# A change to a kernel

A Trainium2 kernel in Tile. Each change is traced through the code before it is run; then its result is given, and at the end why.

## The inputs

From the reference program:

~~~python
D_MODEL = 1024
BATCH = 1
SEQ = 256
DEPTH = 2
CTX_LEN = 256
GRID_W = 64
HEAD_DIM = 64
N_Q_HEADS = 4
N_KV_HEADS = 2
Q_PER_KV = N_Q_HEADS // N_KV_HEADS
Q_W = N_Q_HEADS * HEAD_DIM
KV_W = N_KV_HEADS * HEAD_DIM
FOURIER_GROUPS = 4
FOURIER_GROUP_W = 64
F_W = FOURIER_GROUPS * FOURIER_GROUP_W
N_BRANCH = 4
BRANCH_W = 256
IN_W = 3 * (Q_W + 2 * KV_W) + F_W + N_BRANCH * D_MODEL
Q_BLOCK = 128
WINDOW = 128
NA_KH_MAX = 8
NA_KW = 16
ROPE_THETA = 10000.0
N_EXPERTS = 16
EXPERT_FF = 1024
EC_CAPACITY = 2
N_MOD = 6
DN_ALPHA = (2 * DEPTH) ** 0.25
DN_BETA = (8 * DEPTH) ** -0.25
LN_EPS = 1e-6
RMS_EPS = 1e-6
NEG_INF = -1e30
kernel_name = "hybrid_gated_mixers_ec_moe_dit"
_drawn_inputs = setup_inputs
def setup_inputs(seed: int = 0) -> dict:
    key = jax.random.key(seed)
    ks = jax.random.split(key, 22)
    L, D, E, F = DEPTH, D_MODEL, N_EXPERTS, EXPERT_FF
    def nrm(k, shape, s):
        return jax.random.normal(k, shape, jnp.float32) * s
    return {
        "x": nrm(ks[0], (BATCH, SEQ, D), 1.0),
        "c": nrm(ks[1], (BATCH, D), 1.0),
        "ctx": nrm(ks[2], (BATCH, CTX_LEN, D), 1.0),
        "c_ctx": nrm(ks[3], (D,), 1.0),
        "w_mod": nrm(ks[4], (L, D, N_MOD * D), 0.5 * D ** -0.5),
        "b_mod": nrm(ks[5], (L, N_MOD * D), 0.02),
        "w_in": nrm(ks[6], (L, D, IN_W), D ** -0.5),
        "qk_gain": 1.0 + nrm(ks[7], (L, 2, HEAD_DIM), 0.1),
        "sink_logit": nrm(ks[8], (L, N_Q_HEADS), 0.5),
        "na_rpb": nrm(ks[9], (L, N_Q_HEADS, 2 * NA_KH_MAX - 1, 2 * NA_KW - 1), 0.5),
        "w_branch": nrm(ks[10], (L, N_BRANCH, BRANCH_W, D), DN_BETA * BRANCH_W ** -0.5),
        "w_out": nrm(ks[11], (L, D, D), DN_BETA * D ** -0.5),
        "ln1_g": 1.0 + nrm(ks[12], (L, D), 0.1),
        "ln1_b": nrm(ks[13], (L, D), 0.02),
        "w_router": nrm(ks[14], (L, D, E), D ** -0.5),
        "w_gate": nrm(ks[15], (L, E, D, F), D ** -0.5),
        "w_up": nrm(ks[16], (L, E, D, F), D ** -0.5),
        "w_down": nrm(ks[17], (L, E, F, D), DN_BETA * F ** -0.5),
        "ln2_g": 1.0 + nrm(ks[18], (L, D), 0.1),
        "ln2_b": nrm(ks[19], (L, D), 0.02),
    }
def setup_inputs(seed=0):
    import zlib
    import numpy as np
    out = dict(_drawn_inputs(seed))
    spreads = {}
    factors = {'ctx': 8.0,
     'c_ctx': 4.642,
     'b_mod': 8.0,
     'qk_gain': 8.0,
     'sink_logit': 171.72,
     'na_rpb': 8.0}
    for name, (base, spread) in spreads.items():
        noise = np.random.default_rng([zlib.crc32(name.encode()), seed]).standard_normal(out[name].shape)
        drawn = base * np.exp(spread * noise) if base else spread * noise
        out[name] = __import__('jax').numpy.asarray(drawn.astype(out[name].dtype))
    for name, factor in factors.items():
        out[name] = (out[name] * factor).astype(out[name].dtype)
    return out
~~~

## The kernel

This version passes the check below. Parts that the changes do not touch are left out, as marked.

~~~python
import math
from collections import deque
from contextlib import ExitStack
import concourse.bass as bass
import concourse.tile as tile
from concourse import mybir
from concourse._compat import with_exitstack
F32 = mybir.dt.float32
F32R = mybir.dt.float32r
AF = mybir.ActivationFunctionType
OP = mybir.AluOpType
AX = mybir.AxisListType.X
PSUM = bass.MemoryType.PSUM
D = 1024
S = 256
L = 2
NE = 16
CAP = 32
FF = 1024
NA = 2 * 8 - 1
NB = 2 * 16 - 1
ALPHA = (2 * L) ** 0.25
EPS = 1e-6
GATE0 = 1792
MIX = {"a": (0, 512), "f": (512, 256), "c": (768, 512), "d": (1280, 512)}
BR = {"a": 0, "f": 1, "c": 2, "d": 3}
# ... lines 27 to 33 stand in the diff
def constants():
    import numpy as np
    f4 = np.float32
    p = np.arange(128)
    blocks = {}
    tok = np.arange(S)
# ... lines 40 to 42 left out
    ch = np.arange(64)
# ... lines 44 to 50 left out
    blocks["cc"], blocks["sc"] = cc, sc
    inv = f4(10000.0) ** (-np.arange(0, 32, 2, dtype=f4) / f4(32))
    cos, sin = np.zeros((S, 64)), np.zeros((S, 64))
    for half, pos in enumerate((tok // 64, tok % 64)):
        a = (pos.astype(f4)[:, None] * inv).astype(np.float64)
        cos[:, half * 32:half * 32 + 32] = np.concatenate([np.cos(a), np.cos(a)], 1)
# ... lines 57 to 64 stand in the diff
    ok = (kc[None, :] >= c0[:128, None]) & (kc[None, :] < c0[:128, None] + 16)
    blocks["nam"] = np.where(ok, 0.0, -1e30)
# ... lines 67 to 72 stand in the diff
    return out, np.eye(128, dtype=f4)
@with_exitstack
def trunk(ctx: ExitStack, tc: tile.TileContext, x, c, ctx_in, c_ctx, w_mod, b_mod, w_in, qk_gain,
          sink_logit, na_rpb, w_branch, w_out, ln1_g, ln1_b, w_router, w_gate, w_up, w_down,
          ln2_g, ln2_b, consts, ident_in, out):
    nc = tc.nc
    V, A, G, T = nc.vector, nc.scalar, nc.gpsimd, nc.tensor
    ctx.enter_context(tc.manual_schedule(engines={mybir.EngineType.SP, mybir.EngineType.Pool}))
# ... lines 81 to 93 stand in the diff
        return pool.tile(shape, dt, name="st", tag="st", bufs=12)
    def ps_mm(shape=(128, 512)):
        return psum.tile(list(shape), F32, name="mm", tag="mm", bufs=4)
    def ps_t(shape=(128, 512)):
        return psum.tile(list(shape), F32, name="pt", tag="pt", bufs=2)
    def ps_s():
        return psum.tile([128, 2, 512], F32, name="ps", tag="ps", bufs=1)
    def bcast_row(ap, n):
        return bass.AP(tensor=ap.tensor, offset=ap.offset, ap=[[0, 128], [1, n]])
    ident = one.tile([128, 128], F32, name="ident")
    A.dma_start(ident, ident_in)
    csrc = one.tile([16, 128], F32, name="csrc")
# ... lines 106 to 111 stand in the diff
    cs_t = const("cs").rearrange("p (t n) -> p t n", t=2)
    cos_t = const("cos").rearrange("p (t n) -> p t n", t=2)
    sin_t = const("sin").rearrange("p (t n) -> p t n", t=2)
    win_t = const("win").rearrange("p (t n) -> p t n", t=2)
    ones = one.tile([128, 128], F32, name="ones")
    V.memset(ones, 1.0)
    neg_half = one.tile([128, 8], F32, name="nhalf")
# ... lines 119 to 128 stand in the diff
    V.memset(affp, 0.0)
# ... lines 130 to 141 stand in the diff
    def silu_c():
        e = t2([16, 128])
        A.activation(e, csrc, AF.Exp, scale=-1.0)
        V.tensor_scalar(e, e, 1.0, None, op0=OP.add)
        V.reciprocal(e, e)
        V.tensor_mul(e, e, csrc)
        p = ps_t([128, 2, 8])
# ... lines 149 to 155 stand in the diff
            def go(t, hf=hf):
                nc.sync.dma_start(t, w_mod[l, hf * 512:hf * 512 + 512, ch * 512:ch * 512 + 512]
# ... lines 158 to 183 stand in the diff
        return modT[l][:, 2 * m + kt // 4, kt % 4, j:j + 1]
    gbc = {}
    def g_bcast(l, m, j):
# ... lines 187 to 197 stand in the diff
        c0, n = MIX[m]
        res = []
        if m == "f":
            def go(t):
                nc.sync.dma_start(t, w_in[l, :, c0:c0 + n].rearrange("(k p) n -> p k n", p=128))
            return [(("in", l, m, 0), [128, 8, 256], go)]
        for hf in range(2):
# ... lines 205 to 209 left out
    def gate_raw(l, i, dp):
        c0 = GATE0 + i * D + dp * 256
# ... lines 212 to 223 left out
    def ex_raw(l, e, kind, q):
        w = {"g": w_gate, "u": w_up, "d": w_down}[kind]
        def go(t):
            nc.sync.dma_start(t, w[l, e, q * 256:q * 256 + 256, :].rearrange("(k p) n -> p k n", p=128))
        return (("ex", l, e, kind, q), [128, 2, D], go)
    events = []
    def ev(fn, raws=(), lead=None):
        events.append((fn, list(raws)))
    split_done = {}
    def split(key):
        src = RAW[key]
        shape = [128, src.shape[1], src.shape[2]]
        hi, lo = w8(shape, F32R), w8(shape, F32R)
        A.activation(hi, src, AF.Copy)
        V.tensor_tensor(lo, src, hi.bitcast(F32), op=OP.subtract)
        split_done[key] = (hi, lo)
    st_ = {}
    def layer(l):
        last = l == L - 1
        NT = 2 if last else 4
        NTOK = NT * 128
        hs = st_.get("h")
        loc = {}
# ... lines 247 to 249 left out
        def ut(kt):
# ... lines 251 to 257 left out
            A.activation(u[:, 256:512], p[:, 2:4].rearrange("p t n -> p (t n)"), AF.Identity,
                         scale=mod_scalar(l, 1, kt, 1), bias=mod_scalar(l, 0, kt, 1))
# ... lines 260 to 266 left out
        def small_loads():
            g6 = one.tile([128, 6, 64], F32, name="g6", tag="g6")
            gq = pool.tile([128, 2, 64], F32, name="gq", tag="gq")
            G.dma_start(gq, bass.AP(tensor=qk_gain.tensor, offset=qk_gain.offset + l * 128, ap=[[0, 128], [1, 128]]))
            V.tensor_copy(g6[:, 0:4], gq[:, 0:1].to_broadcast([128, 4, 64]))
            V.tensor_copy(g6[:, 4:6], gq[:, 1:2].to_broadcast([128, 2, 64]))
            loc["g6"] = g6
            snk = pool.tile([128, 2, 4], F32, name="snk", tag="snk")
# ... lines 275 to 296 stand in the diff
            nts = 4 if (not last or m != "f") else 2
            for t in range(nts):
                a = 256 if last and t >= 2 else 0
                if kp == 0:
                    acc[m, t] = ps_mm([128, n - a])
                p = acc[m, t]
                for kt in (2 * kp, 2 * kp + 1):
                    key = ("in", l, m, 0 if m == "f" else kt // 4)
# ... lines 305 to 310 left out
                if kp == 3:
                    if m == "f":
                        if t == 0:
                            loc["g"] = b4([128, 4, 256])
                        A.activation(loc["g"][:, t], p, AF.Copy)
                    else:
                        xt = t2([128, 512])
                        A.activation(xt[:, a:512], p, AF.Copy)
# ... lines 319 to 325 stand in the diff
            cb = cos_t[:, t].unsqueeze(1).to_broadcast([128, nh, 64])
            s4 = src.rearrange("p h (f b d) -> p h f b d", f=2, b=2)
            b4_ = b.rearrange("p h (f b d) -> p h f b d", f=2, b=2)
            sn = sin_t[:, t].rearrange("p (f b d) -> p f b d", f=2, b=2)
# ... lines 330 to 334 left out
        def post_vec(m, t):
# ... lines 336 to 344 left out
            src = xv
            if m == "a":
# ... lines 347 to 355 left out
                src = xn
# ... lines 357 to 368 left out
        def post_tr(m, t):
# ... lines 370 to 375 left out
            if has_q:
                A.activation(qT[:, :, t * 128:t * 128 + 128], p[:, 0:2], AF.Copy)
            V.tensor_copy(kT[:, :, t * 128:t * 128 + 128], p[:, 2:4])
        br = {}
        def br_alloc(m):
            br[BR[m]] = b4([128, 2, 512])
        def scores(m, u):
# ... lines 383 to 389 stand in the diff
                    q0 = hh * 64
                    T.matmul(s[:, hh], qT[q0:q0 + 64, kv, t * 128:t * 128 + 128], kT[q0:q0 + 64, kv, 0:512],
                             start=True, stop=True)
# ... lines 393 to 403 stand in the diff
                                    op=OP.add)
                sv = s
                snk = loc["snk"][:, :, 2 * kv:2 * kv + 2]
            else:
                _, t = u
                for kv in range(2):
# ... lines 410 to 428 left out
            else:
                dst = nm[:, 0:ng] if ng == 2 else nm[:, 0:4].rearrange("p (h k) -> p h k", h=2)
# ... lines 431 to 435 left out
            if m == "c":
# ... lines 437 to 440 left out
                A.activation(es[:, 0:ng], es[:, 0:ng], AF.Exp)
                V.tensor_tensor(rs[:, 0:ng], rs[:, 0:ng], es[:, 0:ng], op=OP.add)
            V.reciprocal(rs[:, 0:ng], rs[:, 0:ng])
            for n, (hh, a, b, _h) in enumerate(groups):
                V.tensor_scalar(P[:, hh, a:b], P[:, hh, a:b], rs[:, n:n + 1], None, op0=OP.mult)
            loc["P", m, u] = P
# ... lines 447 to 453 stand in the diff
                        kt = 2 * a + k2
                        for hh in range(2):
                            T.transpose(p[:, k2, hh], P[:, hh, kt * 128:kt * 128 + 128], ident)
# ... lines 457 to 463 stand in the diff
                        for hh in range(2):
                            a = kv * 256 + kt * 128
                            T.transpose(p[:, kv, hh], P[:, hh, a:a + 128], ident)
                    dst = pt[:, kt]
                    (A.activation(dst, p, AF.Copy) if kt else V.tensor_copy(dst, p))
            loc["pt", m, u] = pt
        def pv(m, u):
            pt = loc["pt", m, u]
            b = br[BR[m]]
            if u[0] == "lat":
                _, t, kv = u
# ... lines 475 to 480 left out
            else:
                _, t = u
# ... lines 483 to 510 left out
        mg = {}
        def gate_mm(i, dt):
# ... lines 513 to 520 left out
            loc["gp"] = p
        def prod_mm(i, dt):
            wb = RAW["wb", l, i]
            p = ps_mm([128, NTOK])
            for k in range(2):
                T.matmul(p, wb[:, k, dt * 128:dt * 128 + 128], br[i][:, k, 0:NTOK], start=k == 0, stop=k == 1)
# ... lines 527 to 541 stand in the diff
            hi, lo = w8([128, 4, 512], F32R), w8([128, 4, 512], F32R)
            loc["mh", hf], loc["ml", hf] = hi, lo
# ... lines 544 to 551 stand in the diff
                h = b4([128, D])
                src = (x[0] if t < 2 else ctx_in[0])
                nc.sync.dma_start(h, src[(t % 2) * 128:(t % 2) * 128 + 128, :])
# ... lines 555 to 561 stand in the diff
        def y_mm(n, t):
            p = ps_mm()
            k = 0
            for kt in range(8):
                hi, lo = split_done["wo", l, n, kt // 4]
# ... lines 567 to 590 left out
        NS = NT // 2
        def router():
# ... lines 593 to 606 left out
            nm, e, sm = st([128, 4]), t2([128, 4, NE]), st([128, 4])
# ... lines 608 to 617 left out
        def choose():
# ... lines 619 to 629 left out
            for t in range(2):
                T.transpose(p[:, t], cur[:, t * 128:t * 128 + 128], ident[0:64, 0:64])
            mk = t2([128, 2, 64])
            V.tensor_copy(mk, p)
            p = ps_t([128, 2, 64])
            T.matmul(p[:, 0], const("tri"), mk[:, 0], start=True, stop=True)
            T.matmul(p[:, 1], ones, mk[:, 0], start=True, stop=False)
# ... lines 637 to 643 stand in the diff
                                    mk[:, t, s * 32:s * 32 + NE].unsqueeze(2).to_broadcast([128, NE, 32]),
                                    const("iota").unsqueeze(1).to_broadcast([128, NE, 32]), op=OP.is_equal)
# ... lines 646 to 652 stand in the diff
                    kt = 2 * k2 + q
                    for s in range(NS):
                        for t in range(2):
                            T.matmul(p[:, q, s], st_["h"][2 * s + t][:, kt * 128:kt * 128 + 128],
                                     loc["oh"][t][:, 4 * gr:4 * gr + 4, s * 32:s * 32 + 32],
                                     start=t == 0, stop=t == 1)
# ... lines 659 to 665 stand in the diff
                        else:
                            V.tensor_scalar(dst, p[:, q, s], mod_scalar(l, 4, kt, s), mod_scalar(l, 3, kt, s),
# ... lines 668 to 711 stand in the diff
                T.transpose(p[:, q], a[:, q * 128:q * 128 + 128], ident)
            hT = t2([128, 4, 128])
            A.activation(hT, p, AF.Copy)
            pd = ps_mm()
            for f in range(8):
                w = RAW["ex", l, e, "d", f // 2]
                fh, q = f // 4, f % 4
# ... lines 719 to 791 stand in the diff
            V.tensor_tensor(m, m, g, op=OP.mult)
            V.scalar_tensor_tensor(h, h, ALPHA, m, op0=OP.mult, op1=OP.add)
            bn = st([128, 2, 6])
            for n in range(2):
# ... lines 796 to 831 left out
        if l == 0:
            def start():
                silu_c()
                load_bias(0)
            ev(start)
# ... lines 837 to 843 stand in the diff
            ev(lambda kt=kt: ut(kt))
        modq = deque()
        if l == 0:
            for ch in range(4, 12):
                modq.append((0, ch))
            for ch in range(12):
# ... lines 850 to 862 left out
        for m in ms:
            rs = in_raw(l, m)
            for r in rs:
                hf = r[0][3]
# ... lines 867 to 869 left out
        for n, (m, kp) in enumerate(seq):
            while nxt < len(keys) and seq.index(keys[nxt]) <= n + 1:
                r = order[keys[nxt]]
                split_ev(r[0], r)
# ... lines 874 to 879 stand in the diff
                    def al():
                        br_alloc("f")
                    f_(al)
                    for s in range(NS):
                        f_(lambda s=s: fourier_a(s))
                        f_(lambda s=s: fourier_b(s), mark=("br", 1) if s == NS - 1 else None)
                else:
                    for t in range(4):
                        ev(lambda m=m, t=t: post_vec(m, t))
                        f_(lambda m=m, t=t: post_tr(m, t))
                    attn_fill(m)
            run_fill(2)
            if modq and n % 2 == 1 and n > 1:
# ... lines 893 to 900 stand in the diff
        pend = [None]
        for n, (i, dp) in enumerate(tiles):
            if dp == 0:
                until(("br", i))
                ev(lambda: None, [wb_raw(l, i)])
            for d2 in range(2):
                dt = dp * 2 + d2
                def unit(i=i, dt=dt):
                    gate_mm(i, dt)
                    pp = prod_mm(i, dt)
# ... lines 911 to 916 left out
                ev(unit)
                run_fill(1 if len(fill) < 20 else 2)
            if modq and n % 1 == 0:
                for _ in range(2 if len(modq) > 16 - n else 1):
                    if not modq:
                        break
# ... lines 923 to 930 stand in the diff
            gate_post(*pend[0])
        if l == 0:
            ev(lambda: None, [(("hre",), None, lambda _: reload_h())])
        ev(last_gate)
        def prep():
            for j in range(NS):
# ... lines 937 to 940 left out
        for hf in range(2):
# ... lines 942 to 944 left out
        for n in range(2):
            for t in range(NT):
# ... lines 947 to 954 left out
                if n == 0 and t == NT - 1:
                    for hf in range(2):
                        split_ev(("wo", l, 1, hf), wo_raw(l, 1, hf))
        def y_last():
            y_post(*yp[0])
            ln_apply(yp[0][1], "ln1", loc["bn", yp[0][1]])
        ev(y_last)
        ev(router)
# ... lines 963 to 992 stand in the diff
    for t in range(4):
        h = b4([128, D])
        src = x[0] if t < 2 else ctx_in[0]
        nc.sync.dma_start(h, src[(t % 2) * 128:(t % 2) * 128 + 128, :])
        h0.append(h)
    st_["h"] = h0
    for l in range(L):
# ... lines 1000 to 1021 stand in the diff
_INS = ['x', 'c', 'ctx', 'c_ctx', 'w_mod', 'b_mod', 'w_in', 'qk_gain', 'sink_logit', 'na_rpb', 'w_branch',
        'w_out', 'ln1_g', 'ln1_b', 'w_router', 'w_gate', 'w_up', 'w_down', 'ln2_g', 'ln2_b']
_OUTS = [((1, 256, 1024), 'float32')]
def kernel(**inputs):
# ... lines 1026 to 1033 left out
    for name, a in [(n, _np.ascontiguousarray(inputs[n])) for n in _INS] + [("consts", tables), ("eye", eye)]:
        arrays[f"in_{name}_dram"] = a
        args.append(nc.dram_tensor(f"in_{name}_dram", a.shape, _mybir.dt.from_np(a.dtype), kind="ExternalInput").ap())
    for i, (shape, dtype) in enumerate(_OUTS):
        dt = _mybir.dt.from_np(_np.dtype(dtype))
        args.append(nc.dram_tensor(f"out_{i}_dram", shape, dt, kind="ExternalOutput").ap())
# ... lines 1040 to 1044 left out
~~~

## The check

Each version is built for the chip and then run in the instruction-level simulator with its race detector on. The run must end, and the outputs must be finite and agree with the reference within bounds. A version can fail by a data race, a semaphore race, a deadlock, NaN or inf, wrong values, a read of memory that it has not written, or a refusal by the build. The simulator fills memory that was never written with NaN and refuses most reads of bytes that still belong to an earlier tile. Tile gives a tile its slot at its first write; tiles of one tag take their slots in the order in which the code first writes them, while other ready work may be reordered; a deadlock over slots is found when the kernel is built.

## Change 1, to the kernel above

~~~diff
--- before.py
+++ after.py
@@ -27,7 +27,7 @@
 CONST_COLS = {}
 _o = 0
 for _n, _w in (("cs", 1024), ("cc", 128), ("sc", 128), ("cos", 128), ("sin", 128),
-               ("win", 512), ("nam", 64), ("tri", 128), ("flip", 128), ("iota", 32)):
+               ("win", 256), ("nam", 64), ("tri", 128), ("flip", 128), ("iota", 32), ("sel", 2)):
     CONST_COLS[_n] = (_o, _o + _w)
     _o += _w
 N_CONST = _o
@@ -57,8 +57,8 @@
         sin[:, half * 32:half * 32 + 32] = np.concatenate([-np.sin(a), np.sin(a)], 1)
     blocks["cos"] = cos.reshape(2, 128, 64).transpose(1, 0, 2).reshape(128, 128)
     blocks["sin"] = sin.reshape(2, 128, 64).transpose(1, 0, 2).reshape(128, 128)
-    win = np.where(np.abs(tok[:, None] - tok[None, :]) <= 128, 0.0, -1e30)
-    blocks["win"] = win.reshape(2, 128, S).transpose(1, 0, 2).reshape(128, 512)
+    lower = np.where(p[None, :] <= p[:, None], 0.0, -1e30)
+    blocks["win"] = np.concatenate([lower, lower.T], 1)
     col = tok % 64
     c0 = np.clip(col - 8, 0, 48)
     kc = np.arange(64)
@@ -67,6 +67,7 @@
     blocks["tri"] = (p[:, None] <= p[None, :]).astype(f4)
     blocks["flip"] = (p[:, None] // 64 * 64 + 63 - p[:, None] % 64 == p[None, :]).astype(f4)
     blocks["iota"] = np.broadcast_to(np.arange(1, 33), (128, 32))
+    blocks["sel"] = (p[:, None] % 32 == np.arange(2)[None, :]).astype(f4)
     out = np.empty((128, N_CONST), f4)
     for n, (a, b) in CONST_COLS.items():
         out[:, a:b] = blocks[n]
@@ -81,13 +82,14 @@
     one = ctx.enter_context(tc.tile_pool(name="one", bufs=1))
     pool = ctx.enter_context(tc.tile_pool(name="pool", bufs=1))
     psum = ctx.enter_context(tc.tile_pool(name="psum", bufs=1, space=PSUM))
-    N_RAW, N_W8, N_B4, N_T2 = 4, 8, 15, 8
+    N_RAW, N_W8, N_T2 = 4, 8, 7
+    N4 = {"b4": 10, "qk": 4, "p": 2, "pt": 2}
     def raw_t(shape):
         return pool.tile(shape, F32, name="raw", tag="raw", bufs=N_RAW)
     def w8(shape, dt=F32):
         return pool.tile(shape, dt, name="w8", tag="w8", bufs=N_W8)
-    def b4(shape, dt=F32):
-        return pool.tile(shape, dt, name="b4", tag="b4", bufs=N_B4)
+    def b4(shape, tag="b4"):
+        return pool.tile(shape, F32, name=tag, tag=tag, bufs=N4[tag])
     def t2(shape, dt=F32):
         return pool.tile(shape, dt, name="t2", tag="t2", bufs=N_T2)
     def st(shape, dt=F32):
@@ -106,6 +108,7 @@
     G.dma_start(csrc[0:8], c.rearrange("o (k p) -> (o k) p", p=128))
     G.dma_start(csrc[8:16], c_ctx.rearrange("(k p) -> k p", p=128))
     cst = one.tile([128, N_CONST], F32, name="cst")
+    A.dma_start(cst, consts)
     def const(n):
         a, b = CONST_COLS[n]
         return cst[:, a:b]
@@ -119,10 +122,8 @@
     V.memset(neg_half, -0.5)
     c_st = one.tile([128, 8, 32], F32, name="c_st")
     V.memset(c_st, 0.0)
-    brow, bT, modT = [], [], []
+    bT, modT = [], []
     for l in range(L):
-        brow.append(one.tile([128, 4, 128], F32, name=f"brow{l}"))
-        V.memset(brow[l], 0.0)
         bT.append(one.tile([128, 48], F32, name=f"bT{l}"))
         modT.append(one.tile([128, 12, 4, 2], F32, name=f"modT{l}"))
     affp = one.tile([128, 2, 2, 32], F32, name="affp")
@@ -130,12 +131,6 @@
     def load_bias(l):
         bsrc = t2([48, 128])
         G.dma_start(bsrc, b_mod[l].rearrange("(k p) -> k p", p=128))
-        for j in range(2):
-            for n, c0 in enumerate((4, 10)):
-                for g in range(4):
-                    G.dma_start(brow[l][g * 32 + j:g * 32 + j + 1, 2 * n:2 * n + 2, :],
-                                bass.AP(tensor=b_mod.tensor, offset=b_mod.offset + l * 6 * D + c0 * 512 + g * 128,
-                                        ap=[[1, 1], [512, 2], [1, 128]]))
         p = ps_t([128, 48])
         T.transpose(p, bsrc, ident[0:48, 0:48])
         V.tensor_copy(bT[l], p)
@@ -149,7 +144,6 @@
         T.transpose(p.rearrange("p j k -> p (j k)"), e, ident[0:16, 0:16])
         V.tensor_copy(c_st[:, :, 0:2].rearrange("p k j -> p j k"), p)
     RAW = {}
-    mrows = {}
     def mod_raw(l, ch):
         out_ = []
         for hf in range(2):
@@ -158,26 +152,23 @@
                                   .rearrange("(k p) n -> p k n", p=128))
             out_.append((("mod", l, ch, hf), [128, 4, 512], go))
         return out_
+    mrows = {}
     def mod_mm(l, ch):
-        p = ps_t([128, 128])
-        for kt in range(8):
-            w = RAW["mod", l, ch, kt // 4]
+        p = ps_t()
+        for r in range(2):
             for g in range(4):
-                T.matmul(p[g * 32:g * 32 + 32, :], c_st[:, kt, :], w[:, kt % 4, g * 128:g * 128 + 128],
-                         start=kt == 0, stop=kt == 7)
-        tag, n = ("grow", 8) if ch in (4, 5, 10, 11) else ("mrow", 2)
-        m = pool.tile([128, 128], F32, name=tag, tag=tag, bufs=n)
+                kt = 4 * r + g
+                T.matmul(p[g * 32:g * 32 + 32, :], c_st[:, kt, :], RAW["mod", l, ch, r][:, g, :],
+                         start=r == 0, stop=r == 1)
+        m = t2([128, 512])
         mrows[l, ch] = m
-        if ch in (4, 5, 10, 11):
-            V.tensor_add(m, p, brow[l][:, (0, 1)[ch % 2] + (2 if ch > 5 else 0), :])
-        else:
-            V.tensor_copy(m, p)
+        V.tensor_copy(m, p)
     def mod_tr(l, ch):
-        p = ps_t([128, 4, 32])
-        T.transpose(p.rearrange("p g j -> p (g j)"), mrows[l, ch], ident)
+        p = ps_t([128, 4, 2])
+        for g in range(4):
+            T.matmul(p[:, g], mrows[l, ch][:, g * 128:g * 128 + 128], const("sel"), start=True, stop=True)
         mt = modT[l][:, ch]
-        V.tensor_tensor(mt, p[:, :, 0:2],
-                        bT[l][:, ch * 4:ch * 4 + 4].unsqueeze(2).to_broadcast([128, 4, 2]), op=OP.add)
+        V.tensor_tensor(mt, p, bT[l][:, ch * 4:ch * 4 + 4].unsqueeze(2).to_broadcast([128, 4, 2]), op=OP.add)
         if ch in (2, 3, 8, 9):
             V.tensor_scalar(mt, mt, 1.0, None, op0=OP.add)
     def mod_scalar(l, m, kt, j):
@@ -187,11 +178,10 @@
         t = b4([128, D])
         gbc[l, m, j] = t
         for n in range(2):
-            row = mrows[l, 2 * m + n]
             p = ps_mm()
             for g in range(4):
-                q = g * 32 + j
-                T.matmul(p[:, g * 128:g * 128 + 128], ident[:, q:q + 1].to_broadcast([128, 128]), row,
+                T.matmul(p[:, g * 128:g * 128 + 128],
+                         modT[l][:, 2 * m + n, g, j:j + 1].to_broadcast([128, 128]), ident,
                          start=True, stop=True)
             A.activation(t[:, n * 512:n * 512 + 512], p, AF.Copy)
     def in_raw(l, m):
@@ -275,22 +265,23 @@
             G.dma_start(snk[:, 0], bass.AP(tensor=sink_logit.tensor, offset=sink_logit.offset + l * 4, ap=[[0, 128], [1, 4]]))
             V.tensor_scalar(snk[:, 1], snk[:, 0], 8.0, None, op0=OP.mult)
             loc["snk"] = snk
-            tz = one.tile([128, 4, 6, 64], F32, name="tz", tag="tz")
-            for h2 in range(2):
-                rz = b4([128, 2, 6, 64])
-                for hf in range(2):
-                    for q in range(2):
-                        off = na_rpb.offset + (l * 4 + 2 * h2 + q) * NA * NB + (5 - hf) * NB - 48
-                        G.dma_start(rz[hf * 64:hf * 64 + 64, q],
-                                    bass.AP(tensor=na_rpb.tensor, offset=off, ap=[[1, 64], [NB, 6], [1, 64]]))
-                for q in range(2):
-                    p = ps_t([128, 384])
-                    T.matmul(p, const("flip"), rz[:, q].rearrange("p s k -> p (s k)"), start=True, stop=True)
-                    A.activation(tz[:, 2 * h2 + q].rearrange("p s k -> p (s k)"), p, AF.Copy, scale=8.0)
-            loc["tz"] = tz
             wr = one.tile([128, 8, NE], F32, name="wr", tag="wr")
             G.dma_start(wr, w_router[l].rearrange("(k p) e -> p k e", p=128))
             loc["wr"] = wr
+        def bias_table():
+            loc["tz"] = []
+            for h2 in range(2):
+                tz = b4([128, 2, 6, 64])
+                loc["tz"].append(tz)
+                for q in range(2):
+                    rz = t2([128, 6, 64])
+                    for hf in range(2):
+                        off = na_rpb.offset + (l * 4 + 2 * h2 + q) * NA * NB + (5 - hf) * NB - 48
+                        G.dma_start(rz[hf * 64:hf * 64 + 64],
+                                    bass.AP(tensor=na_rpb.tensor, offset=off, ap=[[1, 64], [NB, 6], [1, 64]]))
+                    p = ps_t([128, 384])
+                    T.matmul(p, const("flip"), rz.rearrange("p s k -> p (s k)"), start=True, stop=True)
+                    A.activation(tz[:, q].rearrange("p s k -> p (s k)"), p, AF.Copy, scale=8.0)
         acc = {}
         def proj_unit(m, kp):
             c0, n = MIX[m]
@@ -319,7 +310,7 @@
                         loc["x", m, t] = xt
         qk, vv = {}, {}
         def post_alloc(m):
-            qk[m] = (b4([128, 2, 512]), b4([128, 2, 512]))
+            qk[m] = (b4([128, 2, 512], "qk"), b4([128, 2, 512], "qk"))
             vv[m] = pool.tile([128, 4, 128], F32, name="v", tag="v", bufs=2)
         def rope(dst, src, t, nh):
             b = t2([128, 6, 64])[:, 0:nh]
@@ -383,7 +374,7 @@
             qT, kT = qk[m]
             s = ps_s()
             nm, rs = st([128, 8]), st([128, 8])
-            P = b4([128, 2, 512])
+            P = b4([128, 2, 512], "p")
             if u[0] == "lat":
                 _, t, kv = u
                 for hh in range(2):
@@ -393,11 +384,12 @@
                 groups = [(hh, 0, 512, 2 * kv + hh) for hh in range(2)]
                 ng = 2
                 if m == "c":
-                    V.tensor_tensor(s[:, :, 0:256], s[:, :, 0:256],
-                                    win_t[:, t].unsqueeze(1).to_broadcast([128, 2, 256]), op=OP.add)
+                    a = 128 * (1 - t)
+                    V.tensor_tensor(s[:, :, a:a + 128], s[:, :, a:a + 128],
+                                    win_t[:, t].unsqueeze(1).to_broadcast([128, 2, 128]), op=OP.add)
                 if m == "d":
                     a = (2 - 2 * t) * 64
-                    tzv = loc["tz"].rearrange("p h s k -> p h (s k)")[:, 2 * kv:2 * kv + 2, a:a + 256]
+                    tzv = loc["tz"][kv].rearrange("p h s k -> p h (s k)")[:, :, a:a + 256]
                     V.tensor_tensor(s[:, :, 0:256], s[:, :, 0:256], tzv, op=OP.add)
                     s4 = s[:, :, 0:256].rearrange("p h (r k) -> p h r k", k=64)
                     V.tensor_tensor(s4, s4, const("nam").unsqueeze(1).unsqueeze(1).to_broadcast([128, 2, 4, 64]),
@@ -447,7 +439,7 @@
         def p_tr(m, u):
             P = loc["P", m, u]
             if u[0] == "lat":
-                pt = b4([128, 4, 2, 128])
+                pt = b4([128, 4, 2, 128], "pt")
                 for a in range(2):
                     p = ps_t([128, 2, 2, 128])
                     for k2 in range(2):
@@ -457,7 +449,7 @@
                     dst = pt[:, 2 * a:2 * a + 2]
                     (A.activation(dst, p, AF.Copy) if a else V.tensor_copy(dst, p))
             else:
-                pt = b4([128, 2, 2, 2, 128])
+                pt = b4([128, 2, 2, 2, 128], "pt")
                 for kt in range(2):
                     p = ps_t([128, 2, 2, 128])
                     for kv in range(2):
@@ -527,15 +519,13 @@
             return p
         def gate_post(i, dt, gp, pp):
             e = t2([128, NTOK])
-            A.activation(e, gp, AF.Exp, scale=-1.0)
-            V.tensor_scalar(e, e, 1.0, None, op0=OP.add)
-            V.reciprocal(e, e)
+            A.activation(e, gp, AF.Tanh, scale=0.5)
             if i == 0:
                 if dt % 2 == 0:
                     mg[dt // 2] = b4([128, 2, 512])
-                V.tensor_tensor(mg[dt // 2][:, dt % 2, 0:NTOK], e, pp, op=OP.mult)
+                V.scalar_tensor_tensor(mg[dt // 2][:, dt % 2, 0:NTOK], e, 1.0, pp, op0=OP.add, op1=OP.mult)
             else:
-                V.tensor_tensor(e, e, pp, op=OP.mult)
+                V.scalar_tensor_tensor(e, e, 1.0, pp, op0=OP.add, op1=OP.mult)
                 m = mg[dt // 2][:, dt % 2, 0:NTOK]
                 G.tensor_tensor(m, m, e, op=OP.add)
         def merged_split(hf):
@@ -544,8 +534,10 @@
             for q in range(2):
                 src = mg[2 * hf + q][:, :, 0:NTOK]
                 h_, l_ = hi[:, 2 * q:2 * q + 2, 0:NTOK], lo[:, 2 * q:2 * q + 2, 0:NTOK]
-                A.activation(h_, src, AF.Copy)
-                V.tensor_tensor(l_, src, h_.bitcast(F32), op=OP.subtract)
+                A.activation(h_, src, AF.Copy, scale=0.5)
+                for k in range(2):
+                    V.scalar_tensor_tensor(l_[:, k], src[:, k], 0.5, h_[:, k].bitcast(F32),
+                                           op0=OP.mult, op1=OP.subtract)
         def reload_h():
             hs_ = []
             for t in range(4):
@@ -555,7 +547,8 @@
                 hs_.append(h)
             st_["h"] = hs_
         def ln_load(key, g_, b_):
-            t = (b4([128, D]), b4([128, D]))
+            tag = "b4" if key == "ln1" else "p"
+            t = (b4([128, D], tag), b4([128, D], tag))
             G.dma_start(t[0], bcast_row(g_[l], D))
             G.dma_start(t[1], bcast_row(b_[l], D))
             loc[key] = t
@@ -637,7 +630,7 @@
             T.matmul(p[:, 1], const("tri"), mk[:, 1], start=False, stop=True)
             V.tensor_tensor(mk, p, mk, op=OP.mult)
             W = 32 * NS
-            oh = [b4([128, NE, W]) for _ in range(2)]
+            oh = [b4([128, NE, W], "qk") for _ in range(2)]
             for t in range(2):
                 for s in range(NS):
                     V.tensor_tensor(oh[t][:, :, s * 32:s * 32 + 32],
@@ -646,7 +639,7 @@
             loc["oh"] = oh
         W = 32 * NS
         def gather(gr):
-            xs = w8([128, 8, 4, W])
+            xs = [b4([128, 4, 4, W], g) for g in ("p", "pt")]
             for k2 in range(4):
                 p = ps_mm([128, 2, NS, 4, 32])
                 for q in range(2):
@@ -659,7 +652,7 @@
                 for q in range(2):
                     kt = 2 * k2 + q
                     for s in range(NS):
-                        dst = xs[:, kt, :, s * 32:s * 32 + 32]
+                        dst = xs[kt // 4][:, kt % 4, :, s * 32:s * 32 + 32]
                         if (q + s) % 2:
                             A.activation(dst, p[:, q, s], AF.Identity, scale=mod_scalar(l, 4, kt, s),
                                          bias=mod_scalar(l, 3, kt, s))
@@ -668,44 +661,37 @@
                                             op0=OP.mult, op1=OP.add)
             loc["xs", gr] = xs
         def scat_mat(gr):
-            dup = 128 // W
-            ow = []
-            for t in range(2):
-                o = t2([128, 4, dup, W])
-                ow.append(o.rearrange("p e u c -> p e (u c)"))
-                for s in range(NS):
-                    oh = loc["oh"][t][:, 4 * gr:4 * gr + 4, s * 32:s * 32 + 32]
-                    af = affp[:, t, s, 4 * gr:4 * gr + 4]
-                    for u in range(dup):
-                        G.tensor_tensor(o[:, :, u, s * 32:s * 32 + 32], oh,
-                                        af.unsqueeze(2).to_broadcast([128, 4, 32]), op=OP.mult)
-            sm = [b4([128, 2, 2, 128]) for _ in range(2)]
-            for h in range(2):
-                p = ps_t([128, 2, 2, 128])
-                for q in range(2):
-                    for t in range(2):
-                        T.transpose(p[:, q, t], ow[t][:, 2 * h + q], ident)
-                A.activation(sm[h], p, AF.Copy)
+            ow = t2([128, NS, 2, 4, 32])
+            for s in range(NS):
+                for t in range(2):
+                    G.tensor_tensor(ow[:, s, t], loc["oh"][t][:, 4 * gr:4 * gr + 4, s * 32:s * 32 + 32],
+                                    affp[:, t, s, 4 * gr:4 * gr + 4].unsqueeze(2).to_broadcast([128, 4, 32]),
+                                    op=OP.mult)
+            p = ps_t([128, NS, 2, 128])
+            for s in range(NS):
+                for t in range(2):
+                    T.transpose(p[:, s, t], ow[:, s, t].rearrange("p e c -> p (e c)"), ident)
+            sm = pool.tile([128, NS, 2, 128], F32, name="sm", tag="sm", bufs=2)
+            A.activation(sm, p, AF.Copy)
             loc["sm", gr] = sm
+            loc["y", gr] = [b4([128, D], "qk") for _ in range(NS)]
         moe = {}
+        def swiglu(n, pg, pu):
+            a = t2([n, 512])
+            A.activation(a, pg, AF.Tanh, scale=0.5)
+            V.scalar_tensor_tensor(a, a, 1.0, pg, op0=OP.add, op1=OP.mult)
+            V.scalar_tensor_tensor(a, a, 0.5, pu, op0=OP.mult, op1=OP.mult)
+            return a
         def gu0(e):
             xs = loc["xs", e // 4]
             pg, pu = ps_mm(), ps_mm()
-            for q in range(4):
+            for kt in range(8):
                 for kind, p in (("g", pg), ("u", pu)):
-                    w = RAW["ex", l, e, kind, q]
-                    for k in range(2):
-                        kt = 2 * q + k
-                        for fh in range(2):
-                            T.matmul(p[fh * 64:fh * 64 + 64], xs[:, kt, e % 4], w[:, k, fh * 512:fh * 512 + 512],
-                                     start=kt == 0, stop=kt == 7)
-            a = t2([128, 512])
-            A.activation(a, pg, AF.Exp, scale=-1.0)
-            V.tensor_scalar(a, a, 1.0, None, op0=OP.add)
-            V.reciprocal(a, a)
-            V.tensor_tensor(a, a, pg, op=OP.mult)
-            V.tensor_tensor(a, a, pu, op=OP.mult)
-            return a
+                    w = RAW["ex", l, e, kind, kt // 2]
+                    for fh in range(2):
+                        T.matmul(p[fh * 64:fh * 64 + 64], xs[kt // 4][:, kt % 4, e % 4],
+                                 w[:, kt % 2, fh * 512:fh * 512 + 512], start=kt == 0, stop=kt == 7)
+            return swiglu(128, pg, pu)
         def down0(e, a):
             p = ps_t([128, 4, 128])
             for q in range(4):
@@ -719,73 +705,55 @@
                 for dh in range(2):
                     T.matmul(pd[dh * 64:dh * 64 + 64], hT[:, q, fh * 64:fh * 64 + 64],
                              w[:, f % 2, dh * 512:dh * 512 + 512], start=f == 0, stop=f == 7)
-            y = t2([128, 512])
-            A.activation(y, pd, AF.Copy)
-            return y
-        def scat0(e, y):
-            sm = loc["sm", e // 4][(e % 4) // 2]
-            for s in range(2):
-                for t in range(2):
-                    p = ps_s()
-                    for dh in range(2):
-                        r = dh * 64 + s * 32
-                        T.matmul(p[:, dh], sm[r:r + 32, e % 2, t], y[r:r + 32], start=True, stop=True)
-                    pv_ = p.rearrange("p a b -> p (a b)")
-                    if e == 0:
-                        moe[2 * s + t] = b4([128, D])
-                        V.tensor_copy(moe[2 * s + t], pv_)
-                    else:
-                        V.tensor_tensor(moe[2 * s + t], moe[2 * s + t], pv_, op=OP.add)
+            r = (e % 4) * 32
+            for dh in range(2):
+                for s in range(2):
+                    src = pd[dh * 64 + s * 32:dh * 64 + s * 32 + 32]
+                    dst = loc["y", e // 4][s][r:r + 32, dh * 512:dh * 512 + 512]
+                    (V.tensor_copy(dst, src) if s else A.activation(dst, src, AF.Copy))
         def gu1(e):
             xs = loc["xs", e // 4]
             p = ps_mm()
-            for q in range(4):
+            for kt in range(8):
                 for j, kind in enumerate(("g", "u")):
-                    w = RAW["ex", l, e, kind, q]
-                    for k in range(2):
-                        kt = 2 * q + k
-                        for fh in range(2):
-                            r = j * 64 + fh * 32
-                            T.matmul(p[r:r + 32], xs[:, kt, e % 4], w[:, k, fh * 512:fh * 512 + 512],
-                                     start=kt == 0, stop=kt == 7)
-            a = t2([64, 512])
-            A.activation(a, p[0:64], AF.Exp, scale=-1.0)
-            V.tensor_scalar(a, a, 1.0, None, op0=OP.add)
-            V.reciprocal(a, a)
-            V.tensor_tensor(a, a, p[0:64], op=OP.mult)
-            V.tensor_tensor(a, a, p[64:128], op=OP.mult)
-            return a
+                    w = RAW["ex", l, e, kind, kt // 2]
+                    for fh in range(2):
+                        r = j * 64 + fh * 32
+                        T.matmul(p[r:r + 32], xs[kt // 4][:, kt % 4, e % 4],
+                                 w[:, kt % 2, fh * 512:fh * 512 + 512], start=kt == 0, stop=kt == 7)
+            return swiglu(64, p[0:64], p[64:128])
         def down1(e, a):
             p = ps_t([128, 4, 64])
             for q in range(4):
                 T.transpose(p[:, q], a[:, q * 128:q * 128 + 128], ident[0:64, 0:64])
             hT = t2([128, 4, 64])
             A.activation(hT, p, AF.Copy)
-            pd = ps_mm()
-            for q in range(4):
-                for fh in range(2):
-                    f = fh * 4 + q
-                    w = RAW["ex", l, e, "d", f // 2]
+            pd = ps_mm([128, 256])
+            for f in range(8):
+                w = RAW["ex", l, e, "d", f // 2]
+                fh, q = f // 4, f % 4
+                for dq in range(4):
+                    T.matmul(pd[dq * 32:dq * 32 + 32], hT[:, q, fh * 32:fh * 32 + 32],
+                             w[:, f % 2, dq * 256:dq * 256 + 256], start=f == 0, stop=f == 7)
+            r = (e % 4) * 32
+            for dq in range(4):
+                dst = loc["y", e // 4][0][r:r + 32, dq * 256:dq * 256 + 256]
+                src = pd[dq * 32:dq * 32 + 32]
+                (V.tensor_copy(dst, src) if dq % 2 else A.activation(dst, src, AF.Copy))
+        def scat(gr):
+            for s in range(NS):
+                for t in range(2):
+                    p = ps_s()
                     for dh in range(2):
-                        r = dh * 64 + fh * 32
-                        T.matmul(pd[r:r + 32], hT[:, q, fh * 32:fh * 32 + 32],
-                                 w[:, f % 2, dh * 512:dh * 512 + 512], start=q == 0, stop=q == 3)
-            y = t2([128, 512])
-            A.activation(y, pd, AF.Copy)
-            return y
-        def scat1(e, y):
-            sm = loc["sm", e // 4][(e % 4) // 2]
-            for t in range(2):
-                p = ps_s()
-                for dh in range(2):
-                    r = dh * 64
-                    T.matmul(p[:, dh], sm[r:r + 64, e % 2, t], y[r:r + 64], start=True, stop=True)
-                pv_ = p.rearrange("p a b -> p (a b)")
-                if e == 0:
-                    moe[t] = b4([128, D])
-                    V.tensor_copy(moe[t], pv_)
-                else:
-                    V.tensor_tensor(moe[t], moe[t], pv_, op=OP.add)
+                        T.matmul(p[:, dh], loc["sm", gr][:, s, t], loc["y", gr][s][:, dh * 512:dh * 512 + 512],
+                                 start=True, stop=True)
+                    pv_ = p.rearrange("p a b -> p (a b)")
+                    k = 2 * s + t
+                    if gr == 0:
+                        moe[k] = b4([128, D])
+                        V.tensor_copy(moe[k], pv_)
+                    else:
+                        V.tensor_tensor(moe[k], moe[k], pv_, op=OP.add)
         def moe_end(t):
             h, m = st_["h"][t], moe[t]
             g = gbc[l, 5, t // 2]
@@ -837,7 +805,6 @@
             for ch in range(4):
                 ev(lambda ch=ch: mod_mm(0, ch), mod_raw(0, ch))
                 ev(lambda ch=ch: mod_tr(0, ch))
-            ev(lambda: None, [(("cst",), None, lambda _: nc.sync.dma_start(cst, consts))])
         ev(small_loads)
         ev(ut_alloc)
         for kt in range(8):
@@ -874,6 +841,8 @@
                 nxt += 1
             if kp == 0 and m != "f":
                 ev(lambda m=m: post_alloc(m))
+            if kp == 2 and m == "d":
+                ev(bias_table)
             ev(lambda m=m, kp=kp: proj_unit(m, kp))
             if kp == 3:
                 if m == "f":
@@ -893,8 +862,7 @@
                 ll, ch = modq.popleft()
                 ev(lambda ll=ll, ch=ch: (load_bias(1) if (ll, ch) == (1, 0) else None))
                 ev(lambda ll=ll, ch=ch: mod_mm(ll, ch), mod_raw(ll, ch))
-                if ch not in (4, 5, 10, 11):
-                    ev(lambda ll=ll, ch=ch: mod_tr(ll, ch))
+                ev(lambda ll=ll, ch=ch: mod_tr(ll, ch))
         tiles = [(i, dp) for i in range(4) for dp in range(4)]
         r0 = gate_raw(l, 0, 0)
         split_ev(r0[0], r0)
@@ -923,8 +891,7 @@
                     ll, ch = modq.popleft()
                     ev(lambda ll=ll, ch=ch: (load_bias(1) if (ll, ch) == (1, 0) else None))
                     ev(lambda ll=ll, ch=ch: mod_mm(ll, ch), mod_raw(ll, ch))
-                    if ch not in (4, 5, 10, 11):
-                        ev(lambda ll=ll, ch=ch: mod_tr(ll, ch))
+                    ev(lambda ll=ll, ch=ch: mod_tr(ll, ch))
         while fill:
             run_fill(1)
         def last_gate():
@@ -963,30 +930,28 @@
         ev(choose)
         ev(lambda: gather(0))
         ev(lambda: scat_mat(0))
-        gu, down, scat = (gu1, down1, scat1) if last else (gu0, down0, scat0)
-        prevy = [None]
+        gu, down = (gu1, down1) if last else (gu0, down0)
         for e in range(NE):
             gus = [ex_raw(l, e, k, q) for q in range(4) for k in ("g", "u")]
-            ds = [ex_raw(l, e, "d", q) for q in ((0, 2, 1, 3) if last else (0, 1, 2, 3))]
+            ds = [ex_raw(l, e, "d", q) for q in range(4)]
             box = {}
             def s1(e=e, box=box):
                 box["a"] = gu(e)
             ev(s1, gus)
-            if prevy[0] is not None:
-                ev(lambda pb=prevy[0], e=e: scat(e - 1, pb["y"]))
+            if e % 4 == 0 and e:
+                ev(lambda e=e: scat(e // 4 - 1))
             if e % 4 == 2 and e < 14:
                 ev(lambda e=e: gather(e // 4 + 1))
                 ev(lambda e=e: scat_mat(e // 4 + 1))
             def s2(e=e, box=box):
-                box["y"] = down(e, box["a"])
+                down(e, box["a"])
             ev(s2, ds)
-            prevy[0] = box
         def moe_prep():
             for j in range(NS):
                 g_bcast(l, 5, j)
             ln_load("ln2", ln2_g, ln2_b)
         ev(moe_prep)
-        ev(lambda pb=prevy[0]: scat(NE - 1, pb["y"]))
+        ev(lambda: scat(3))
         for t in range(NT):
             ev(lambda t=t: moe_end(t))
     h0 = []
@@ -1000,22 +965,23 @@
         layer(l)
     LEAD = 16
     flat = [(j, r) for j, (fn, rs) in enumerate(events) for r in rs]
-    pos = 0
-    exn = [0]
+    pos, used, n_ex = 0, 0, 0
     for j, (fn, rs) in enumerate(events):
-        need = 0
-        while pos < len(flat) and (flat[pos][0] <= j or (pos < len(flat) and
-              sum(1 for q in flat[max(0, pos - LEAD):pos] if q[0] > j) < LEAD)):
+        used += len(rs)
+        while pos < min(len(flat), used + LEAD):
             key, shape, go = flat[pos][1]
+            if key[0] == "ex" and ("wo", key[1], 1, 1) not in split_done:
+                break
             if shape is None:
-                if flat[pos][0] > j + 6:
-                    break
                 go(None)
             else:
-                is_ex = key[0] == "ex"
-                if is_ex and flat[pos][0] > j and not any(e[0] == "x" for e in ()):
-                    pass
-                RAW[key] = raw_t(shape)
+                if key[0] == "ex":
+                    ring = n_ex % (N_RAW + N_W8)
+                    n_ex += 1
+                    RAW[key] = raw_t(shape) if ring < N_RAW else w8(shape)
+                else:
+                    n_ex = 0
+                    RAW[key] = raw_t(shape)
                 go(RAW[key])
             pos += 1
         fn()
~~~

### Trace

1. Hunks in order.
- Constants: "win" 512 to 256 columns, "sel" added (2 columns).
- Tags: `b4` 15 slots become b4 10, qk 4, p 2, pt 2; t2 8 to 7.
- `cst` is loaded by `A.dma_start` at the top; its event is removed.
- `brow`, `grow`, `mrow` are removed.
- `mod_mm` uses [128,512] with K split over two RAW halves in r, four g each.
- `mod_tr` is a matmul with `sel`; `g_bcast` reads `modT`.
- `bias_table` moves to event (d, kp 2), with tz as two b4 tiles.
- `win` is added to one 128-column block.
- Gate and SwiGLU use Tanh. `ln_load("ln2")` uses tag p.
- MoE: one-hot in qk, xs in p and pt, new `sm` tag, y in qk, one scatter per group.
- Prefetch loop: ex weights ring over raw and w8 slots.

2. Constants. `win_t = const("win").rearrange("p (t n) -> p t n", t=2)` now gives n=128. Original mask: |q-k|<=128. For t=0, q=p: keys 0..127 are always allowed, and key 128+j needs 128+j-p<=128, so j<=p. `lower` is p[None]<=p[:,None], j<=p. With a=128*(1-0)=128 this matches. For t=1, q=128+p: key j needs j>=p; `lower.T`[p,j] is p<=j, with a=0. This matches. `sel`: 1 where p%32==n, for n=0,1, shape (128,2).

3. `mod_mm`: `p[g*32..] += c_st[:,kt].T @ RAW["mod",l,ch,r][:,g,:]` with kt=4r+g. Quadrant g therefore sums kt=g and kt=4+g over all 512 columns. Old raw half hf holds rows hf*512.., index k, so kt=4r+g is correct. Quadrant partial sums sit at rows g*32+j. `start=r == 0`: each g is a separate quadrant of one bank, so each clear is local to its quadrant. c_st has 32 columns, so all 32 rows of each quadrant are written. `sel` sums the four quadrants: mrows.T @ sel gives [128,2] per g, value = sum over quadrants of row j at column g*128+m. Right. In `mod_tr`, four start=True matmuls go to disjoint columns of one bank; each finishes alone, and a cleared bit does not change data. Column chunk g becomes kt%4, and `bT` column ch*4+g fits.

4. Is `cst` written before use? `A.dma_start(cst, consts)` is emitted before any reader; Tile adds the wait. `const` was formerly first read in `small_loads`; now in `mod_tr`, still after. No other use of the "cst" event key appears in the printed lines.

5. `g_bcast`: lhsT = modT[k] broadcast over 128 columns, rhs ident. out[m,n] = sum_k modT[k]*I[k,n] = modT[n]. Correct. The modulation for m=2 (ch 4,5) and m=5 (10,11): modT gets bias, with +1 only for 2,3,8,9. Those chunks now always run `mod_tr`. The stationary slice steps by 0, as the old `ident[:, q:q+1].to_broadcast` did. mrows lives in t2, read by the next event, so its lifetime is short. ch 10,11 for layer 0 must come before moe_prep, as what is left of modq is drained in the gate tiles, by printed lines.

6. Slots of t2: 7. A layer's `loc["x", m, t]` holds four t2 tiles from kp 3 to post_vec, while rope's b is another. bias_table takes four rz tiles in turn before proj d kp 3; each is released after its matmul. The out order is fine. `post_vec` lines are partly unseen.

7. Slots of b4 (10). Layer 0 has h as four b4 tiles, then br (4), loc["g"], tz (2). Does h stay held in projection? `ut` reads `st_["h"]`; in layer 0 h0 is loaded at the start, and a `reload_h` comes after gates, so h frees after ut. In the projection phase: br up to 4, g 1, tz 2 = 7. Gates: br 4, mg 4 = 8. Then reload_h takes four: mg 4 + h 4 = 8, br released after the last prod_mm; in program order the first writes after br releases can wait. h first-writes are DMAs on SP, which is manually scheduled; they may wait for br release, but prod_mm precedes them. mg is released at merged_split. g_bcast for m=2: gbc 2 tiles in `prep`, ln1 2 tiles: h 4 + gbc 2 + ln1 2 = 8, plus mg 4 = 12 with 10 slots. Is that blocked? prep's line list is partly hidden, but prep precedes merged_split events ("for hf in range(2)" left out). Is the order prep first, then merged_split? The event `ev(prep)` is cut; the slots of br free first: mg 4 + h 4 = 8, then gbc 2 = 10, ln1 2 = 12. ln1 tiles would be written by Pool DMAs in `ln_load`, a manually ordered Pool queue; waiting for mg release there blocks Pool only. mg's release needs A and V in merged_split, plus the Pool `G.tensor_tensor(m, m, e)` adds, which are earlier in code. So Pool waiting after them is not a cycle unless merged_split needs a later Pool or SP instruction. Its w8 slots come from earlier splits. The `wo` loads on SP do not wait on these Pool DMAs. The old count was the same peak with 15.

8. In layer 1 h persists as st_["h"] through the layer: 4 b4 (2 used latent). Are all four still held? hs for last layer: h ends updated by moe_end for NT=4 in layer 0; in layer 1 ut reads all four, then h[2:4] frees, as NT=2 after. Projection in layer 1: h 2, br ("f", "c", "d", "a") 4, g 1, tz 2 = 9 ≤10. Gates: h 2 + br 4 + mg 4 = 10, with tz and g released. That exactly fits, if `tz`, last read in d scores, and g, last read in fourier, are free by then. Fits. But the order of allocation: mg[0..3] first written in i=0 tiles, while br[1..3] may be allocated later, by fill. With tz still held during that: h 2 + br 4 + mg 4 + tz 2 = 12. Does it cycle? The mg writes follow in b4 order; tz release needs d scores. br of d must be allocated before its pv. Code order for attn fills is interleaved: `until(("br", i))` forces br[i] fills before tile i. If mg[2] at i=0, dp=2 waits on tz, while the d scores come later in code; A/V are not manual engines and may proceed, but a br tile that the code first writes after mg[2] waits behind it. Count what is held: seq order in `ms` is hidden.

9. Follow this. Fills run as `run_fill(2)` per projection step and per gate unit 1 or 2. Gate for i=0 ("a") needs br 0. If a is the last unit to be filled, all earlier are already in, since the fill is a queue and `until` drains to the mark; then tz is done for d before mg. If order is f,c,d,a or d before a, `until(("br",0))` drains everything. If a precedes d, d remains. In layer 1, if br d is first written before mg[2]: h2, br a, f, c, d, and tz2 give 8; mg[0], mg[1] make 10; mg[2] waits on tz release. tz release then needs d scores, which allocate p and qk, not b4, when br d is already allocated. So the scores themselves need no b4 slot: release is possible provided their code is not behind mg[2] on an in-order scheduler, and other ready work may be reordered. Pool's adds on mg wait only at i≥1. The lines that decide are left out.

10. In layer 0 h frees after ut: b4 g+br 4+tz 2+mg 4 = 11, similar with slack.

11. qk ring (4): two mixers of attention alive. `post_alloc` at kp 0 of a third waits for the first's scores, in fill; same tag order; first writes come in post_tr, itself a fill after the earlier mixer's attention in queue order. No cycle. p ring 2 and pt 2: P written in scores, read in p_tr, then pt read in pv; the interleave depth is in the unseen attn_fill. Two of each allow one unit ahead.

12. MoE. oh: two qk tiles [128,16,64] = 1024 floats, 4 KiB, matching [128,2,512]. y: NS=2 qk tiles per group; oh 2 + y 2 = 4. y of group 1 is allocated in `scat_mat(1)` at e=2, but first written in `down0(4)`, after `scat(0)` at e=4: events at e=4: s1, scat(0), s2. So y frees first. In layer 1, oh 2 + y 1. Good. Next layer's qk frees after scat(3).

13. xs: `b4([128,4,4,W], g)` in p and pt: 16*64*4=4 KiB. Two each. gather(1) at e=2 while group 0 is in use: second slot. gather(2) at e=6: group 0 done. Moe_prep's ln2 takes two p tiles: groups 2 and 3 occupy p; ln2's first needs group 2 (done), second needs group 3, last read by gu(15), which precedes. Pool DMA waits, fine; ln2 loads are used in moe_end. No cycle, since scat(3) needs no later Pool work.

14. y partitions: src at dh*64+s*32, dst at r=(e%4)*32; 32-partition moves across quadrants by A and V copies, each start a quadrant boundary and 32 partitions long. Layer 1's swiglu reads `p[64:128]` with a at 0, as the passing code did: only one PSUM tensor each (`pg` then `pu`). Every y row r for e%4=0..3 and columns 0..1023 is written before scat. In gu1, outputs at r=j*64+fh*32; column 512 each; accumulation per quadrant with start at kt 0. In `down1`, pd[dq*32] over 256 columns, 8 f: f=fh*4+q, a rows fh*32.. with hT column fh*32. Right. W for gu1 is 32, M=32.

15. scat: sm [128, NS,2,128] = transposed [(e c), token]; out[token, d] = sum over 128 (e,c) of ow*y. Right. ow 2*2*4*32=512 fits t2. sm uses bufs 2 at 2 KiB. y row r+c matches e*32+c. PSUM ps_t [128,2,2,128] is one bank.

16. Tanh gate: sigmoid = (tanh(x/2)+1)/2; mg doubled and halved in merged_split: hi=0.5*src, lo=0.5*src-hi. SwiGLU: (tanh+1)*g*0.5*u. Right. `V.scalar_tensor_tensor(l_[:, k]...)` output is F32R as before.

17. Prefetch ring. `used` counts raws up to event j; pos < used+LEAD=16. ex keys wait until ("wo",l,1,1) is split; the break must not starve a needed raw: ex raws are first needed after that split, so fine. With 12 ring slots and order raw×4, w8×8 in rotation, lookahead of 16 gives SP DMAs waiting on slots; SP waits for the readers of the tiles that held those slots. A later key in w8 interleaves with `w8` splits: once an ex tile is queued in w8 after the wo splits, split uses for the next layer come later in code. The wo split tiles of earlier date are read by y_mm, before router. But lookahead: near the end of layer 0's MoE, layer 1 "in" raws go in raw slots; in splits come later, after ex tiles read. LEAD break check is before `fn()`, so wo split must be done in a previous event; the y_last/router events intervene. Do ex w8 writes precede in code any w8 first write needed by their releasers? w8 hi/lo tiles of wo n=1 are read by y_mm events following; y_mm allocates no w8. mh, ml likewise. w8 slots 4 KiB? [128,4,512] is 8 KiB, ex [128,2,1024] is 8 KiB. Equal.

18. Space: b4 15→18 four-KiB slots (+12 KiB); t2 8→7 (-2); sm +4 (2×2 KiB); brow -4 (2×2 KiB); mrow, grow -(8+2)*0.5=-5; tz in `one` -6 KiB; cst -1 KiB. Net about -2 KiB. No refusal from space.

19. Forecast: the arithmetic closes everywhere, and space shrinks. The riskiest access is y in the qk ring, closed by `ev(lambda e=e: scat(e // 4 - 1))` standing before `down`. The residual fault is a slot cycle in b4 at ten slots, whose deciding lines are left out. A pass is expected.

Verdict before the run: it passes the check (chance of passing: 77 in 100).

### Result

The version passed the check.

## Why change 1 passed

A near version deadlocked:

~~~text
DeadlockException: Deadlock detected!
Tile raw_104 (needed by I-105, InstDMACopy from kernel.py::149) is waiting for a slot of tag 'raw' (without tag= or offset=, a tile's tag is its name) of pool 'pool' (bufs=4); all of that tag's slots are held by raw_100, raw_102, raw_96, raw_98.
If the tiles on a line above must be live at the same time, raise bufs= for their tag or give some of them another tag.
  line 999, in kernel: with _tile.TileContext(nc) as tc:
~~~

From that version to this one (the hunks that bear on the fault; 13 others are left out):

~~~diff
--- before.py
+++ after.py
@@ -108,4 +109,5 @@
     G.dma_start(csrc[8:16], c_ctx.rearrange("(k p) -> k p", p=128))
     cst = one.tile([128, N_CONST], F32, name="cst")
+    A.dma_start(cst, consts)
     def const(n):
         a, b = CONST_COLS[n]
@@ -802,5 +806,4 @@
                 ev(lambda ch=ch: mod_mm(0, ch), mod_raw(0, ch))
                 ev(lambda ch=ch: mod_tr(0, ch))
-            ev(lambda: None, [(("cst",), None, lambda _: nc.sync.dma_start(cst, consts))])
         ev(small_loads)
         ev(ut_alloc)
~~~

`mod_tr` now multiplies by `const("sel")`, so `cst` is needed from the first `mod_tr`. Before the change it used only `ident`, so the late load did no harm. `A.dma_start(cst, consts)` at the top keeps `cst` off the SP queue.

In the near version `cst` was an event with `nc.sync.dma_start(cst, consts)`. With `LEAD = 16` the first prefetch emits eight "mod" loads (chunks 0 to 3, two halves each) and then `cst`, on SP, which is manually scheduled.

`mod_mm(0, 0)` runs, so chunk 2 takes chunk 0's slots. The first half of chunk 3 needs a slot freed by `mod_mm(0, 1)`. That writes a `ps_t` tile whose first write follows `mod_tr(0, 0)`'s in code order, and `mod_tr(0, 0)` waits for `cst`, queued on SP behind chunk 3.

This fits the message: four raws hold `bufs=4`, and a fifth waits. Their numbers step by two, one tile and one DMA each, and I-105 is early, like the first prefetch. Likely raw_96 to raw_102 are chunks 1 and 2 and raw_104 is chunk 3; the message does not name the chunks. The deciding rule, tiles of one tag first written in code order, comes from the check's text.

On a chip. No chip run of this version is shown, and a pass in the simulator leaves that open.

The trace in hindsight. The forecast was right, but step 4, which decided this point, closed it only on write-before-read ("Tile adds the wait"); it noted that `mod_tr` now reads `cst` and missed that queue position could deadlock.

Step 10 is false: "g+br 4+tz 2+mg 4 = 11, similar with slack" is one over the ten b4 slots. So step 19's "the arithmetic closes everywhere" is false too. In step 7, "prod_mm precedes them" does not hold in code order: the prefetch loop calls `go(None)` up to 16 loads ahead, and the change removed the `j + 6` limit, so `reload_h` is emitted before the last `prod_mm` events. In step 9, `scores` allocates p, not qk; qk comes from `post_alloc`.

Steps 6, 8, 9 and 11 rested on left-out lines; step 7 on the cut `prep` order. The pass settles for the build that no b4 cycle (steps 7 to 10), and no t2, qk, p, pt or w8 cycle, exists.

To carry over. When a change makes an earlier step read a table, check where that table's load stands in its DMA queue: on a manually scheduled engine, a load queued behind buffers that the new reader indirectly frees closes a cycle, even though Tile adds the data wait.
